# A change to a kernel

A Trainium2 kernel in raw Bass. Each change is traced through the code before it is run; then its result is given, and at the end why.

## The inputs

From the reference program:

~~~python
D_MODEL = 1024
BATCH = 1
SEQ = 512
DEPTH = 2
CONV_CH = D_MODEL // 2
CONV_WIDTH = 31
DIFF_HEADS = 4
DIFF_HEAD_DIM = (D_MODEL // 2) // DIFF_HEADS // 2
DIFF_QK = 2 * DIFF_HEADS * DIFF_HEAD_DIM
DIFF_V = DIFF_HEADS * 2 * DIFF_HEAD_DIM
ROPE_THETA = 500000.0
ROT_DIM = DIFF_HEAD_DIM // 4
GDN_HEADS = 4
GDN_HEAD_DIM = (D_MODEL // 2) // GDN_HEADS
GDN_W = GDN_HEADS * GDN_HEAD_DIM
GDN_CONV = 4
GDN_CHUNK = 64
FOX_HEADS = 4
FOX_HEAD_DIM = (D_MODEL // 2) // FOX_HEADS
FOX_W = FOX_HEADS * FOX_HEAD_DIM
Q_BLOCK = 128
D_FF = ((8 * D_MODEL + 3 * 256 - 1) // (3 * 256)) * 256
EVEN_IN = 2 * CONV_CH + 2 * DIFF_QK + DIFF_V
ODD_IN = 4 * GDN_W + 2 * GDN_HEADS + 3 * FOX_W + FOX_HEADS
MIX_W = CONV_CH + DIFF_V
kernel_name = 'hybrid_conformer_diffattn_gdn_fox'
~~~

The reference program's inputs, by name, type and shape:

~~~text
x: float32 [1, 512, 1024]
mix_norm_w: float32 [2, 1024]
ffn_norm_w: float32 [2, 1024]
final_norm_w: float32 [1024]
w_in_even: float32 [1, 1024, 2560]
conv_w: float32 [1, 31, 512]
conv_b: float32 [1, 512]
conv_ln_w: float32 [1, 512]
conv_ln_b: float32 [1, 512]
lambda_q1: float32 [1, 64]
lambda_k1: float32 [1, 64]
lambda_q2: float32 [1, 64]
lambda_k2: float32 [1, 64]
diff_subln_w: float32 [1, 128]
gdn_conv_w: float32 [1, 4, 1536]
w_in_odd: float32 [1, 1024, 3596]
gdn_a_log: float32 [1, 4]
gdn_dt_bias: float32 [1, 4]
gdn_norm_w: float32 [1, 128]
fox_forget_bias: float32 [1, 4]
w_out: float32 [2, 1024, 1024]
w_gate: float32 [2, 1024, 2816]
w_up: float32 [2, 1024, 2816]
w_down: float32 [2, 2816, 1024]
~~~

## The kernel

This version passes the check below. Parts that the changes do not touch are left out, as marked.

~~~python
import math
import numpy as np
import concourse.bass as bass
from concourse import mybir
P = 128
S = 512
D = 1024
NB = S // P
KD = D // P
FF = 2816
KF = FF // P
H = 4
TAPS, GTAPS = 31, 4
# ... lines 14 to 16 left out
T_OUT0 = T_IN0 + 20
# ... lines 18 to 42 left out
V_LNW = V_CONVB + 4
# ... lines 44 to 49 left out
V_PICK = V_STACK + 32
V_SPLIT = V_PICK + 16
N_VEC = V_SPLIT + 4
PICK_CUM, PICK_K, PICK_Q, PICK_FORGET = 0, 4, 8, 12
GROUPS, SHIFTS, TAP_STEPS = 4, 4, 6
# ... lines 55 to 62 stand in the diff
LEVELS = [1, 2, 4, 8, 16, 32, 64]
def odd_tile(e):
    return T_IN1 + e + (1 if e >= HEAD_TILE else 0)
STEP_Z1, STEP_Z6, STEP_W, STEP_V, STEP_O, STEP_S, STEP_B, STEP_N = 2, 13, 15, 16, 17, 18, 19, 20
def gdn_list(i):
    return [k for k in list(range(STEP_S + 1)) + [STEP_N, STEP_B] if not (i == NB - 1 and k == STEP_S) and not (i == 0 and k == STEP_W)]
def gdn_made(engine, i):
# ... lines 70 to 72 left out
    if engine == "act":
        return ["eg", "decay", "Z1", "Z2", "Z3", "Z4", "Z5", "T5", "Z6", "vn", "osq", "root", "normed"]
# ... lines 75 to 85 left out
def even_order():
    order = []
    order += [("v", 0), ("cw", 0), ("v", 1), ("cw", 1), ("v", 2), ("norm", 0), ("v", 3), ("norm_bc", 0), ("v_evac", 0), ("cw", 2)]
    order += [("qk", (0, part)) for part in range(4)] + [("qk_evac", 0), ("cw", 3)]
    order += [("qk", (1, 0)), ("qk", (1, 1)), ("rope", 0), ("qk", (1, 2)), ("qk", (1, 3)), ("qk_evac", 1)]
    for n, slot in enumerate(SLOTS):
        kind = slot[0]
        last = SLOTS[n - 1] if n else ("q", 1)
# ... lines 94 to 101 stand in the diff
            after[1].append(("diff_w", n - 2))
        if last[0] != "c":
            after[1].append(("lo", QK_TILE_1 + RING if not n else slot_tile(n - 1) + RING))
# ... lines 105 to 122 stand in the diff
                    order.append(("conv", (slot[1], part)))
            elif kind == "q":
                order.append(("qk", (slot[1], part)))
            else:
                order.append(("val_gate", (n, part)))
# ... lines 128 to 145 stand in the diff
        if c:
            order.append(("conv_lo", c - 1))
    return order + [("conv_lo", 3)]
PLAN = ("ktttttkatbtatbtttttattattbtbttababttatabttabtatbabatbattabeeooaeotaeebooteeooaeeooeaoabteettootbeeab"
# ... lines 150 to 154 left out
def odd_streams():
# ... lines 156 to 158 left out
    for e in range(12, 28):
        tiles += [("tile", (e, part)) for part in range(4)] + [("evac", e)]
        if e >= 24:
            tiles.append(("z_silu", e - 24))
# ... lines 163 to 165 left out
def odd_order():
    streams = {name: iter(items) for name, items in odd_streams().items()}
    order = [next(streams[name]) for name in PLAN]
# ... lines 169 to 197 left out
def build(nc, x_d, w_d, vec_d, row_d, const_d, rope_d, out_d):
# ... lines 199 to 204 left out
    def at(name, shape, dt, offset):
        t = nc.alloc_sbuf_tensor_at(name, [P] + list(shape), dt, offset=offset)
        return t, offset + (int(np.prod(shape)) * size[dt] + 31) // 32 * 32
# ... lines 208 to 217 left out
    squares, _ = at("squares", [4, S], f32, at_work)
# ... lines 219 to 223 left out
    AA, p = at("AA", [KF, 2, S], f32r, p)
# ... lines 225 to 237 left out
    ost, q = at("ost", [2, 16], f32, q)
    subw, q = at("subw", [1], f32, q)
# ... lines 240 to 252 left out
    gexp, q = at("gexp", [3, NB, H], f32, q)
    l2s, q = at("l2s", [NB, 8], f32, q)
    assert q <= at_A, (q, at_A)
    at_M = at_A + 8 * 2 * S * 4
# ... lines 257 to 269 stand in the diff
    wbuf, q = at("wbuf", [2, S], f32, q)
    ub0, q = at("ub0", [PAD + S + 2], f32, q)
    assert q <= at_A + 4 * 2 * S * 4
# ... lines 273 to 284 stand in the diff
    y_low, _ = at("y_low", [H, S], f32r, at_M)
    y_high, _ = at("y_high", [H, S], f32r, at_M + H * S * 4)
    ktok, q = at("ktok", [NB, H, P], f32, q)
    vtok, q = at("vtok", [NB, H, P], f32, q)
    at_z = q
    fbuf, _ = at("fbuf", [2, S], f32, at_z)
    FT, _ = at("FT", [2, NB, P], f32, at_z + 2 * S * 4)
    zT, q = at("zT", [H, S], f32, q)
    last_fox, _ = at("last_fox", [2, S], f32r, q)
# ... lines 294 to 297 left out
    cin, _ = at("cin", [S + GTAPS - 1], f32, at_A)
    hrow, _ = at("hrow", [S], f32, at_z)
# ... lines 300 to 306 left out
    G5, _ = at("G5", [5, H, P], f32, at_work)
    gbufs = [[G8[:, n] for n in range(6)], [G8[:, 6], G8[:, 7]] + [G5[:, n] for n in range(4)]]
    St_b = G5[:, 4]
    outT, _ = at("outT", [KD, S], f32, at_H)
    PS = nc.alloc_psum_tensor("PS", [P, 8, S], f32)
    ident, cums, ones = consts[:, 0], consts[:, 1], consts[:, 2]
# ... lines 313 to 316 left out
    def per_head(ap):
        return ap.unsqueeze(2).broadcast_to([P, H, P])
    def blk(b):
        return slice(b * P, (b + 1) * P)
# ... lines 321 to 331 left out
    def sem(name):
        if name not in sems:
            sems[name] = nc.alloc_semaphore(name)
        return sems[name]
# ... lines 336 to 346 left out
    gdn_mm, gdn_act, gdn_dve, gdn_pool = [[sem(f"gdn{n}_{e}") for n in range(2)] for e in ("products", "act", "dve", "pool")]
# ... lines 348 to 351 left out
    tile_used, evacuated = sem("tile_used"), sem("evacuated")
# ... lines 353 to 355 left out
    y_ready = sem("y_ready")
    down_done = sem("down_done")
    out_done = sem("out_done")
    dchain = sem("dve_chain")
    UNITS = [(h, i) for h in range(H) for i in range(NB)]
    FINAL = 4
# ... lines 362 to 369 stand in the diff
    block = nc.Block()
    block.__enter__()
    @block.sync
    def _(sp):
        def load_x(part):
            n0, n1 = X_PART.index(part), KD - X_PART[::-1].index(part)
            sp.dma_start(xT[:, n0:n1], x_d[:, n0:n1]).then_inc(x_loaded[part], 16)
# ... lines 377 to 384 left out
        sp.dma_start(first_raw[:, 0], w_d[2]).then_inc(first_loaded[0], 16)
        load_x(4)
        sp.dma_start(first_raw[:, 1], w_d[3]).then_inc(first_loaded[1], 16)
        sp.dma_start(consts[:, 0:3].rearrange("p a b -> p (a b)"), const_d[:, 0:3 * P]).then_inc(const_loaded, 16)
# ... lines 389 to 397 stand in the diff
                for g in range(GROUPS if c < 2 else GROUPS // 2):
                    sp.dma_start(dst[32 * sh:32 * sh + 32, g], ub[c % 2][32 * g:32 * g + 32, sh:sh + REP]).then_inc(sem(f"replicated{c}"), 16)
        for t in range(FIRST, UNROLLED):
            sp.wait_ge(hi_ready[raw_before(t) % RING], slot_round(raw_before(t)))
# ... lines 402 to 406 left out
            if t in REPLICATE_AFTER:
                replicate(REPLICATE_AFTER.index(t))
# ... lines 409 to 425 left out
    def _(pool):
        nc.gpsimd.memset(rstd[:], 0.0).then_inc(sem("warm_zero"), 1)
        def lo(t):
            pool.wait_ge(hi_ready[t % RING], slot_round(t))
            if t >= RING:
                pool.wait_ge(tile_used, t - RING + 1)
            nc.gpsimd.tensor_tensor(wring[:, t % RING, 1], raw[:, t % RAW], wring[:, t % RING, 0].bitcast(f32),
                                    ALU.subtract).then_inc(lo_ready[t % RING], 1)
# ... lines 434 to 439 left out
        for kind, a in odd_order():
            if kind == "gdn":
                i, b = a
                if b == 0:
                    pool.wait_ge(sem("tok_ready"), 8)
                    nc.gpsimd.tensor_tensor(vtok[:, i], vtok[:, i], per_head(beta[:, i]), ALU.mult).then_inc(gdn_pool[i % 2], 1)
                if b == STEP_V and i < NB - 1:
                    pool.wait_ge(gdn_mm[i % 2], gdn_count("pe", i, STEP_Z6))
                    nc.gpsimd.tensor_tensor(ktok[:, i], ktok[:, i], per_head(kscal[1][:, i]), ALU.mult).then_inc(gdn_pool[i % 2], 1)
    @block.scalar
    def _(act):
        def hi(t):
# ... lines 452 to 455 left out
            if t >= RING:
                act.wait_ge(tile_used, t - RING + 1)
            nc.scalar.activation(wring[:, t % RING, 0], raw_tile(t), ACT.Copy).then_inc(hi_ready[t % RING], 1)
        def feed_hi_(s, n):
            nc.scalar.activation(HH[:, n, 0], xT[:, n], ACT.Copy, scale=vcol(V_NORM + KD * s + n)).then_inc(feed_hi, 1)
        def feed_square(s, n):
# ... lines 462 to 465 left out
            nc.scalar.activation(squares[:, n % 4], xT[:, n], ACT.Square).then_inc(feed_sq, 1)
# ... lines 467 to 474 left out
        def ffn(s, tg, eg, last):
            g0 = KF * s
            with act.Fori(0, KF // 2) as r:
                for c in range(2):
# ... lines 479 to 481 left out
                    for u in range(2):
                        j = 2 * c + u
                        t = tg + RING + j
                        if u:
                            act.wait_ge(sem("ffn_mul"), done)
                            nc.scalar.activation(AA[:, bass.ds(r * 2 + c, 1), 0].rearrange("p a b -> p (a b)"),
                                                 ubuf[:, c], ACT.Copy).then_inc(sem("ffn_hi"), 1)
                        act.wait_ge(raw_loaded[t % RAW], r * (16 * RING // RAW) + raw_count(t))
                        act.wait_ge(tile_used, r * RING + (t - RING + 1))
                        nc.scalar.activation(wring[:, t % RING, 0], raw[:, t % RAW], ACT.Copy).then_inc(hi_ready[t % RING], 1)
            td = tg + 2 * KF
            whole = KF // RING - (1 if last else 0)
            with act.Fori(0, whole) as r:
                for j in range(RING):
                    t = td + RING + j
                    act.wait_ge(raw_loaded[t % RAW], r * (16 * RING // RAW) + raw_count(t))
                    act.wait_ge(tile_used, r * RING + (t - RING + 1))
                    nc.scalar.activation(wring[:, t % RING, 0], raw[:, t % RAW], ACT.Copy).then_inc(hi_ready[t % RING], 1)
# ... lines 500 to 502 left out
        nc.scalar.activation(z8[:].rearrange("p a b -> p (a b)"), rstd[:, 0:8 * NB], ACT.Copy).then_inc(sem("warm_act"), 1)
        act.wait_ge(vec_loaded, 16)
        for n in range(KD):
            act.wait_ge(x_loaded[X_PART[n]], 16)
            feed_hi_(0, n)
            if n < 2:
                act.wait_ge(raw_loaded[0] if n else sem("half_loaded"), 16)
                ins = nc.scalar.activation(wring[:, 0, 0, n * S:(n + 1) * S], raw[:, 0, n * S:(n + 1) * S], ACT.Copy)
# ... lines 511 to 516 left out
        def diff_exp(u):
            n = (u % NB + 1) * P
            for m in range(2):
                act.wait_ge(sem("diff_max"), u + 1)
                if u >= 2 and m == 0:
                    act.wait_ge(sem("diff_w"), u - 1)
# ... lines 523 to 536 stand in the diff
                nc.scalar.activation(mask16[:, 0], ident, ACT.Copy).then_inc(sem("mask16"), 1)
                nc.scalar.activation(mask16[:, 1], cmask, ACT.Copy).then_inc(sem("mask16"), 1)
            if kind == "v":
                hi(a + RING)
            elif kind == "norm":
# ... lines 542 to 547 left out
            elif kind == "gate_evac":
                c, m = SLOTS[a][1:]
                hi(slot_tile(a) + RING)
                if m:
                    act.wait_ge(evacuated, slot_tile(a) + 1)
# ... lines 553 to 570 stand in the diff
            elif kind == "ln_root":
                act.wait_ge(sem("ln_var"), 1)
                nc.scalar.activation(lst[:, 4:8], lst[:, 4:8], ACT.Sqrt).then_inc(sem("ln_root"), 1)
            elif kind == "conv_silu":
                act.wait_ge(sem("ln_scaled"), a + 1)
                nc.scalar.activation(ytmp[:, a], cacc[:, a], ACT.Silu, bias=vcol(V_LNB + a),
                                     scale=vcol(V_LNW + a)).then_inc(sem("y_tmp"), 1)
                act.wait_ge(sem("y_tmp"), a + 1)
                nc.scalar.activation(AA[:, 4 + a, 0], ytmp[:, a], ACT.Copy).then_inc(sem("y_hi"), 1)
            elif kind == "sub_root":
                g = slice(*SUB_COLS[a])
# ... lines 582 to 589 stand in the diff
            feed(1, n, E_OUT0)
            if n >= 4:
                hi(T_OUT0 + RING + n)
        norm_root(1)
# ... lines 594 to 599 left out
        def tok_copy(m):
            act.wait_ge(sem("tok_t"), m + 1)
            nc.scalar.activation((ktok, vtok)[m // 4][:, :, m % 4], PS[:, TOK_BANK[m]].rearrange("p (b c) -> p b c", b=NB),
                                 ACT.Copy).then_inc(sem("tok_ready"), 1)
        for e in range(12):
# ... lines 605 to 613 left out
            nc.scalar.activation(hbuf[:, e % 2], cin[:, 0:S], ACT.Copy, scale=vcol(V_GCONV + GTAPS * e)).then_inc(sem("first_tap"), 1)
# ... lines 615 to 622 left out
            dst = (qT[:, h], kT[:, h], sqb[:, e % 2])[e // 4]
            nc.scalar.activation(dst, hbuf[:, e % 2], ACT.Silu).then_inc(sem("gsilu"), 1)
            if e < 8:
# ... lines 626 to 628 left out
                nc.scalar.activation(sqb[:, e % 2], dst, ACT.Square).then_inc(sem("gsq"), 1)
            if e == 5:
# ... lines 631 to 633 left out
                nc.scalar.activation(beta[:], baf[:, :, 0:4], ACT.Exp, scale=-1.0).then_inc(sem("gate_exp"), 1)
# ... lines 635 to 637 left out
            if e == 7:
                nc.scalar.activation(pick[:], vec[:, V_PICK:V_PICK + 16], ACT.Copy).then_inc(sem("picked"), 1)
# ... lines 640 to 645 left out
        def gdn(i, k):
# ... lines 647 to 659 left out
            elif k == STEP_Z6 - 1:
                product(k)
                nc.scalar.activation(Tb[0:64, :, 0:64], hd(X)[0:64, :, 0:64], ACT.Copy).then_inc(made, 1)
            elif k == STEP_Z6:
                product(k)
                nc.scalar.activation(Zb[64:128, :, 0:64], hd(X)[64:128, :, 0:64], ACT.Copy).then_inc(made, 1)
            elif STEP_Z1 <= k < STEP_Z6 and (k - STEP_Z1) % 2 == 0:
                product(k)
                nc.scalar.activation(Zb, hd(X), ACT.Copy).then_inc(made, 1)
            elif k == STEP_V:
                product(k)
                nc.scalar.activation(Zb, hd(Y), ACT.Copy).then_inc(made, 1)
# ... lines 672 to 676 left out
            elif k == STEP_N:
                act.wait_ge(gdn_dve[st], gdn_count("dve", i, "ms"))
                nc.scalar.activation(ost[:, 0, 4 * i:4 * i + 4], ost[:, 0, 4 * i:4 * i + 4], ACT.Sqrt).then_inc(made, 1)
# ... lines 680 to 684 left out
        def fox_exp(u):
            n = fox_columns(u)
            act.wait_ge(sem("fox_max"), u + 1)
            nc.scalar.activation(fbuf[:, u % 2, 0:n], PS[:, u % 2, 0:n], ACT.Exp, bias=amax[:, 0, u % 2:u % 2 + 1],
                                 accum_out=asum[:, 0, u % 2:u % 2 + 1]).then_inc(sem("fox_exp"), 1)
# ... lines 690 to 697 left out
        for kind, a in odd_order():
# ... lines 699 to 715 left out
                nc.scalar.activation(y_high[:, :, blk(a)], qT[:, :, blk(a)], ACT.Copy).then_inc(sem("y_hi"), 1)
# ... lines 717 to 728 left out
    def _(dve):
        V = nc.vector
# ... lines 731 to 845 left out
        def rope_finish(j):
            dve.wait_ge(rope_loaded, 16)
            dve.wait_ge(sem("rope_mm"), j + 1)
            dst = qk[:, j // 2 + 4 * (j % 2)]
# ... lines 850 to 852 left out
            V.tensor_tensor(dst, dst, sqb[:, j % 2], ALU.add).then_inc(sem("qk_ready"), 1)
        def diff_max(u):
            n = (u % NB + 1) * P
            dve.wait_ge(sem("diff_s"), u + 1)
            bank = 4 + 2 * (u % 2)
            V.tensor_reduce(amax[:, u % 2], PS[:, bank:bank + 2, 0:n], AX.X, ALU.max, negate=True).then_inc(sem("diff_max"), 1)
        def diff_combine(u):
            n = (u % NB + 1) * P
            dve.wait_ge(sem("diff_exp"), 2 * u + 2)
# ... lines 862 to 864 left out
            if u >= 2:
                dve.wait_ge(sem("diff_t"), u - 1)
            V.scalar_tensor_tensor(wbuf[:, u % 2, 0:n], pbuf[:, u % 2, 1, 0:n], arec[:, u % 2, 1:2],
                                   pbuf[:, u % 2, 0, 0:n], ALU.mult, ALU.add).then_inc(sem("diff_w"), 1)
        def y_lo(k, chunk, src):
            dve.wait_ge(sem("y_hi"), k)
            V.tensor_tensor(AA[:, chunk, 1], src, AA[:, chunk, 0].bitcast(f32), ALU.subtract).then_inc(y_ready, 1)
# ... lines 872 to 877 left out
        for kind, a in even_order():
# ... lines 879 to 886 left out
            elif kind == "v_evac":
# ... lines 888 to 890 left out
                dve.wait_ge(tile_used, 4)
                for b in range(NB):
                    V.tensor_scalar(vtk[:, b], PS[:, b], rtok[:, b:b + 1], None, ALU.mult).then_inc(evacuated, 1)
            elif kind == "qk_evac":
                dve.wait_ge(tile_used, QK_TILE[a] + 1)
# ... lines 896 to 904 left out
            elif kind == "gate_evac":
                c, m = SLOTS[a][1:]
                dve.wait_ge(tile_used, slot_tile(a) + 1)
# ... lines 908 to 911 left out
            elif kind == "gate":
# ... lines 913 to 915 left out
                else:
                    dve.wait_ge(sem(f"replicated{a - 2}"), 16 * SHIFTS * GROUPS)
# ... lines 918 to 922 left out
            elif kind == "diff_w":
                diff_combine(a)
            elif kind == "tap":
# ... lines 926 to 928 left out
                if k == 0:
                    dve.wait_ge(sem("gated"), c + 1)
                    V.tensor_scalar(cacc[:, c], src, weight, vcol(V_CONVB + c), ALU.mult, ALU.add).then_inc(sem(f"direct{c}"), 1)
                else:
                    dve.wait_ge(sem(f"direct{c}"), k)
                    V.scalar_tensor_tensor(cacc[:, c], src, weight, cacc[:, c], ALU.mult, ALU.add).then_inc(sem(f"direct{c}"), 1)
            elif kind == "conv_evac":
                dve.wait_ge(sem("conv_mm"), a + 1)
                dve.wait_ge(sem(f"direct{a}"), DIRECT)
                V.tensor_tensor(cacc[:, a], cacc[:, a], PS[:, conv_bank(a)], ALU.add).then_inc(sem("conv_done"), 1)
# ... lines 939 to 945 stand in the diff
            elif kind == "ln_sq_add":
                dve.wait_ge(sem("ln_sq"), a + 1)
                if a > 1:
                    dve.wait_ge(sem("ln_sq_added"), a - 1)
                V.tensor_tensor(lnsq[:, 0], lnsq[:, 0], lnsq[:, a], ALU.add).then_inc(sem("ln_sq_added"), 1)
            elif kind == "ln_centre":
                dve.wait_ge(sem("ln_mean_mm"), 1)
                V.scalar_tensor_tensor(cacc[:, a], PS[:, LN_MEAN], -1.0 / 512, cacc[:, a], ALU.mult, ALU.add).then_inc(sem("ln_centred"), 1)
            elif kind == "ln_var":
                dve.wait_ge(sem("ln_var_mm"), 1)
                V.tensor_scalar(lst[:, 4:8], PS[:, LN_VAR, 0:4], 1.0 / 512, 1e-5, ALU.mult, ALU.add).then_inc(sem("ln_var"), 1)
            elif kind == "ln_rec":
                dve.wait_ge(sem("ln_root"), 1)
                V.reciprocal(lst[:, 4:8], lst[:, 4:8]).then_inc(sem("ln_rstd"), 1)
            elif kind == "ln_scale":
                dve.wait_ge(sem("ln_rstd_bc"), 1)
                V.tensor_tensor(cacc[:, a], cacc[:, a], PS[:, LN_BC], ALU.mult).then_inc(sem("ln_scaled"), 1)
            elif kind == "conv_lo":
# ... lines 964 to 971 stand in the diff
                g = slice(*SUB_COLS[a])
# ... lines 973 to 982 stand in the diff
        down(2, T_DN0, E_DN0)
        for t in range(T_IN1 + RING - LATE, T_IN1 + RING):
            lo(t)
        norm_finish(2, 7)
        def gates_1():
# ... lines 988 to 991 left out
            V.tensor_tensor(z8[:, :, 0:4], baf[:, :, 4:8], srow[:, 4:8].unsqueeze(1).broadcast_to([P, NB, 4]), ALU.add)
            link(V.scalar_tensor_tensor(z8[:, :, 4:8], baf[:, :, 8:12], -1.0, srow[:, 8:12].unsqueeze(1).broadcast_to([P, NB, 4]),
                                        ALU.mult, ALU.subtract))
            V.scalar_tensor_tensor(e8[:], z8[:], -1.0, z8[:], ALU.mult, ALU.min).then_inc(sem("gate_args"), 1)
        def gates_2():
            dve.wait_ge(sem("gate_exp"), 3)
            V.tensor_scalar(e8[:], e8[:], 1.0, None, ALU.add).then_inc(sem("gate_one"), 1)
            link(V.tensor_scalar(beta[:], beta[:], 1.0, None, ALU.add))
            link(V.reciprocal(beta[:], beta[:]))
        def gates_3():
            dve.wait_ge(sem("gate_ln"), 1)
            link(V.scalar_tensor_tensor(sp8[:], z8[:], 0.0, e8[:], ALU.max, ALU.add))
# ... lines 1004 to 1012 left out
        def delta_scalars():
# ... lines 1014 to 1020 left out
            V.tensor_tensor(pairs[:, 1], wanted, pairs[:, 0].bitcast(f32), ALU.subtract).then_inc(sem("pairs_ready"), 1)
        def spread_rows():
            dve.wait_ge(sem("pairs_t"), 1)
            V.tensor_tensor(rows[:], over_heads(PS[:, ROWS_BANK, 0:P]), per_head(vec[:, V_SPLIT:V_SPLIT + 4]), ALU.mult).then_inc(sem("rows_ready"), 1)
        dve.wait_ge(sem("cin_zero"), 1)
        for e in range(12):
            bank = e % 4
            dve.wait_ge(tile_used, odd_tile(e) + 1)
            if e:
                dve.wait_ge(sem("gconv_done"), e)
            V.tensor_tensor(cin[:, GTAPS - 1:], PS[:, bank], rstd[:], ALU.mult).then_inc(evacuated, 1)
# ... lines 1032 to 1045 left out
            if e == HEAD_TILE - 1:
                dve.wait_ge(tile_used, T_IN1 + HEAD_TILE + 1)
# ... lines 1048 to 1054 left out
            if e == 9:
                gates_4()
                dve.wait_ge(sem("l2_mm"), 8)
                V.tensor_scalar(l2s[:].rearrange("p a b -> p (a b)"), PS[:, 7, 0:32], 1e-6, None, ALU.add).then_inc(sem("l2_ms"), 1)
# ... lines 1059 to 1153 left out
        def rest(kind, a):
# ... lines 1155 to 1164 left out
            elif kind == "gy_lo":
                dve.wait_ge(sem("y_hi"), 8 + a + 1)
                V.tensor_tensor(y_low[:, :, blk(a)], qT[:, :, blk(a)], y_high[:, :, blk(a)].bitcast(f32), ALU.subtract).then_inc(y_ready, 1)
        for kind, a in odd_order():
# ... lines 1169 to 1184 left out
    def _(pe):
        def mm(out, lhsT, rhs, start=True, stop=True):
            return nc.tensor.matmul(out, lhsT, rhs, start=start, stop=stop)
# ... lines 1188 to 1196 left out
        def stationary(t, e, src, feed=None):
# ... lines 1198 to 1204 left out
            last.then_inc(tile_used, 1)
        def moving(t0, j, e0):
# ... lines 1207 to 1214 left out
            last.then_inc(tile_used, 1)
        def token_sum(out, src, start=True, stop=True):
            return mm(out, src, ones[:, 0:1], start, stop)
        def spread(out, col):
            return mm(out, col.to_broadcast([P, P]), ident)
        def norm_stats(s, bank):
            pe.wait_ge(ssq_done, 7 * (s + 1))
            for b in range(NB):
                last = token_sum(PS[:, bank, b:b + 1], ssq[:, blk(b)])
            last.then_inc(norm_sum, 1)
        def norm_spread(s, bank):
            pe.wait_ge(norm_tok, s + 1)
            for b in range(NB):
                last = spread(PS[:, bank, blk(b)], rtok[:, b:b + 1])
            last.then_inc(norm_bc, 1)
        def diff_scores(u):
            h, i = UNITS[u]
            n = (i + 1) * P
            if u >= 2:
                pe.wait_ge(sem("diff_exp"), 2 * (u - 1))
            for m in range(2):
                bank = 4 + 2 * (u % 2) + m
                part = slice(64 * m, 64 * m + 64)
                mm(PS[:, bank, 0:n], qk[part, h, blk(i)], qk[part, 4 + h, 0:n], True, False)
            for m in range(2):
                bank = 4 + 2 * (u % 2) + m
                last = mm(PS[:, bank, blk(i)], mask16[:, 0], mask16[:, 1], False, True)
            last.then_inc(sem("diff_s"), 1)
        def transpose_w(u, src, bank):
            h, i = UNITS[u]
# ... lines 1245 to 1253 stand in the diff
                pe.wait_ge(evacuated, 4)
                return
            before = SLOTS[n - 2]
            if before[0] == "g":
# ... lines 1258 to 1260 left out
            else:
                pe.wait_ge(sem("conv_done"), before[1] + 1)
        def tile_part(t, bank, part):
            for k in (2 * part, 2 * part + 1):
                last = product(PS[:, bank], wpair(t % RING, blk(k)), (HH[:, k, 0], HH[:, k, 1]), k == 0, k == KD - 1)
            if part == 3:
                last.then_inc(tile_used, 1)
        pe.wait_ge(sem("warm_zero"), 1)
        for n in range(WARM):
            mm(PS[:, 6], rstd[:, 0:P], rstd[:]).then_inc(sem("warm_mm"), 1)
        for kind, a in even_order():
            if kind == "v":
# ... lines 1273 to 1284 left out
                last.then_inc(tile_used, 1)
# ... lines 1286 to 1288 left out
            elif kind == "norm_bc":
                norm_spread(0, 7)
                pe.wait_ge(sem("lam_prod"), 2)
                mm(PS[:, 6, 0:2], ones[0:64, :], lam[0:64, 0:2]).then_inc(sem("lam_sum"), 1)
            elif kind == "qk":
                j, part = a
# ... lines 1295 to 1299 left out
            elif kind == "val_gate":
                n, part = a
# ... lines 1302 to 1305 left out
            elif kind == "conv":
                c, part = a
                if part == 0:
                    bank_free(SLOTS.index(("c", c)))
                    pe.wait_ge(sem("filter"), c + 1)
                    pe.wait_ge(sem(f"replicated{c}"), 16 * SHIFTS * GROUPS)
                src = replicas[c]
                for r in (2 * part, 2 * part + 1):
                    for g in range(GROUPS):
                        last = mm(PS[32 * g:32 * g + 32, conv_bank(c)], cw[:, (GROUPS * c + g) * TAP_STEPS + r], src[:, g, 4 * r:4 * r + S],
                                  r == 0, r == TAP_STEPS - 1)
                if part == TAP_STEPS // 2 - 1:
                    last.then_inc(sem("conv_mm"), 1)
            elif kind == "rope":
                pe.wait_ge(rope_loaded, 16)
                pe.wait_ge(evacuated, QK_TILE[a] + 1)
                mm(PS[:, QK_BANK[a]], rope[:, 2 * S:], hbuf[:, a % 2]).then_inc(sem("rope_mm"), 1)
# ... lines 1323 to 1327 left out
                diff_scores(a)
            elif kind == "diff_t":
                pe.wait_ge(sem("diff_w"), a + 1)
                if a:
# ... lines 1332 to 1348 stand in the diff
            elif kind == "ln_bc":
                pe.wait_ge(sem("ln_rstd"), 1)
# ... lines 1351 to 1371 stand in the diff
                    arrived(T_OUT0 + n)
# ... lines 1373 to 1379 stand in the diff
        for n, k in [(n, k) for k in (4, 5) for n in range(RING)] + [(n, k) for n in range(RING) for k in (6, 7)]:
            pe.wait_ge(y_ready, k + 1)
            last = product(PS[:, n], wpair((T_OUT0 + n) % RING, blk((k + 4) % KD)), (AA[:, k, 0], AA[:, k, 1]), False, k == KD - 1)
            if k == KD - 1:
                last.then_inc(tile_used, 1)
        for n in range(RING, KD):
            arrived(T_OUT0 + n)
            pe.wait_ge(evacuated, E_OUT0 + n - 3)
            for k in range(KD):
                last = product(PS[:, n % 4], wpair((T_OUT0 + n) % RING, blk((k + 4) % KD)), (AA[:, k, 0], AA[:, k, 1]), k == 0, k == KD - 1)
            last.then_inc(tile_used, 1)
        def ffn(s, tg, eg, norm):
# ... lines 1392 to 1397 left out
            with pe.Fori(1, KF // 2) as r:
                for j in range(RING):
                    t = tg + j
                    slot = t % RING
                    pe.wait_ge(hi_ready[slot], r + slot_round(t))
                    pe.wait_ge(lo_ready[slot], r + slot_round(t))
# ... lines 1404 to 1406 left out
                    last.then_inc(tile_used, 1)
            td = tg + 2 * KF
            pe.wait_ge(evacuated, eg + 2 * KF)
            for k in range(RING):
# ... lines 1411 to 1414 left out
                last.then_inc(tile_used, 1)
            with pe.Fori(1, KF // RING) as r:
                for j in range(RING):
# ... lines 1418 to 1424 left out
                    last.then_inc(tile_used, 1)
# ... lines 1426 to 1429 left out
            for n in range(KD):
                for k in rest:
                    last = product(PS[:, n], wpair((td + k) % RING, blk(n)), (AA[:, k, 0], AA[:, k, 1]), False, k == KF - 1)
                    if n == KD - 1:
                        last.then_inc(tile_used, 1)
# ... lines 1435 to 1451 left out
        for k in range(KD):
            for e in range(2):
# ... lines 1454 to 1457 left out
                if k == KD - 1:
                    last.then_inc(tile_used, 1)
# ... lines 1460 to 1603 left out
        for kind, a in odd_order():
# ... lines 1605 to 1658 left out
def kernel(x, mix_norm_w, ffn_norm_w, final_norm_w, w_in_even, conv_w, conv_b, conv_ln_w, conv_ln_b,
# ... lines 1660 to 1693 left out
    taps = np.zeros((SHIFTS * TAP_STEPS, 512), np.float32)
# ... lines 1695 to 1697 left out
    taps = taps.reshape(TAP_STEPS, SHIFTS, 4 * GROUPS, 32).transpose(1, 3, 2, 0).reshape(P, 4 * GROUPS * TAP_STEPS)
    kind, block, head = np.arange(P) % 64 // 16, np.arange(P) % 16 // 4, np.arange(P) % 4
# ... lines 1700 to 1720 left out
~~~

## The check

Each version is built for the chip and then run in the instruction-level simulator with its race detector on. The run must end, and the outputs must be finite and agree with the reference within bounds. A version can fail by a data race, a semaphore race, a deadlock, NaN or inf, wrong values, a read of memory that it has not written, or a refusal by the build. The simulator fills memory that was never written with NaN and refuses most reads of bytes that still belong to an earlier tile. The race detector takes semaphore waits and drains, with what follows from them, as order. Queue order serves between TensorE's matmuls and transposes, except in the row-tile case below; on another engine it does not order a compute instruction's write after an earlier compute instruction's read, whatever the distance. It also counts as data races, when nothing orders them, two engines on one PSUM bank and 32-partition quadrant, reads included; two matmuls from different row tiles of one tiling mode into one bank and quadrant; and two Pool instructions in which different Q7 cores both read or both write the same 16 partitions, the cores being counted from each operand's start partition. A wait on an engine's compute instruction covers its earlier compute instructions. Most reads of SBUF or PSUM bytes last written under another tensor's name are refused, padding included.

## Change 1, to the kernel above

~~~diff
--- before.py
+++ after.py
@@ -55,8 +55,8 @@
 FIRST_DIRECT = SHIFTS * TAP_STEPS
 DIRECT = TAPS - FIRST_DIRECT
 V_DIRECT = V_CONVW + 4 * GROUPS * TAP_STEPS
-TAP_SLOTS = ((3, 4, 5, 6, 7, 8, 8), (9, 10, 11, 12, 13, 14, 14), (12, 13, 14, 15, 15, 16, 16), (16, 16, 16, 17, 17, 17, 17))
-REPLICATE_AFTER = (13, 19, 23, 24)
+TAP_SLOTS = ((3, 4, 4, 5, 5, 7, 8), (8, 9, 9, 10, 10, 13, 13), (13, 13, 14, 14, 15, 15, 15), (16, 16, 16, 16, 17, 17, 17))
+REPLICATE_AFTER = (13, 17, 21, 24)
 UNROLLED = 28
 PAD, REP = TAPS - 1, S + 4 * TAP_STEPS - 4
 LAG = 6
@@ -94,8 +94,10 @@
         after = [[], [], [], []]
         if last[0] == "q":
             after[0].append(("rope", last[1]))
-        if last[0] == "g" and last[2] == 1:
+        if last[0] == "g" and last[2] == 1 and last[1] < 3:
             after[0].append(("gate", last[1]))
+        if 4 <= n < 17:
+            after[0].append(("diff_v", n - 4))
         if 3 <= n < 17:
             after[1].append(("diff_t", n - 3))
         if 2 <= n < 17:
@@ -105,18 +107,20 @@
         if 1 <= n < 17:
             after[2].append(("diff_s", n - 1))
             after[3].append(("diff_m", n - 1))
-        if n in (6, 10, 14):
-            after[2].append(("diff_v", (n - 6) // 4))
         if n == 16:
-            after[3] += [("sub_sum", 0), ("sub_ms", 0), ("sub_root", 0), ("sub_rec", 0)]
+            after[0] += [("sub_ms", 0), ("sub_root", 0)]
+            after[1] += [("sub_rec", 0)]
+            after[2] += [("sub_mul", 0), ("sub_mul", 1)]
         if n == 17:
-            after[0] += [("diff_t", 14), ("diff_w", 15), ("sub_bc", 0)]
-            after[1] += [("sub_mul", 0), ("sub_bc", 1), ("sub_hi", 0)]
-            after[2] += [("diff_t", 15), ("sub_mul", 1), ("sub_lo", 0), ("sub_hi", 1), ("sub_bc", 2)]
-            after[3] += [("diff_v", 3), ("sub_mul", 2), ("sub_hi", 2), ("sub_lo", 1)]
+            after[0] += [("diff_v", 13), ("diff_t", 14), ("sub_t", 0)]
+            after[1] += [("diff_w", 15), ("sub_hi", 0), ("sub_t", 1), ("sub_mul", 2)]
+            after[2] += [("sub_lo", 0), ("ln_sum", 0), ("sub_hi", 1)]
         taps = [("tap", (c, k)) for c in range(4) for k in range(DIRECT) if TAP_SLOTS[c][k] == n]
-        for part in range(3):
-            after[part] += taps[part * len(taps) // 3:(part + 1) * len(taps) // 3]
+        if kind == "q":
+            after[0] += taps
+        else:
+            for part in range(3):
+                after[part] += taps[part * len(taps) // 3:(part + 1) * len(taps) // 3]
         for part in range(4):
             if kind == "c":
                 if part < TAP_STEPS // 2:
@@ -128,18 +132,20 @@
             if part < 3 or n < 17:
                 order += after[part]
         order.append({"c": ("conv_evac", slot[1]), "q": ("qk_evac", slot[1]), "g": ("gate_evac", n)}[kind])
-        if kind == "c" and slot[1]:
+        if kind == "c" and 0 < slot[1] < 3:
             order.append(("ln_add", slot[1]))
+        if slot == ("q", 6):
+            order.append(("replicate", 2))
         if slot == ("g", 3, 1):
-            order.append(("replicate", 2))
-        if slot == ("c", 1):
+            order.append(("gate", 3))
             order.append(("replicate", 3))
-    order += after[3]
-    order += [("sub_lo", 2), ("ln_sum", 0)] + [("ln_centre", c) for c in range(4)]
-    order += [("out_heads", (0, 0, 2)), ("sub_sum", 1), ("out_heads", (0, 2, 3)), ("sub_ms", 1), ("sub_root", 1), ("sub_rec", 1),
-              ("ln_sq_add", 1), ("ln_sq_add", 2), ("out_heads", (1, 0, 3)), ("ln_sq_add", 3), ("sub_bc", 3), ("sub_mul", 3), ("sub_hi", 3),
-              ("sub_lo", 3), ("ln_var_sum", 0), ("out_heads", (2, 0, 3)), ("ln_var", 0), ("ln_root", 0), ("ln_rec", 0), ("ln_bc", 0),
-              ("out_heads", (3, 0, 3))]
+    order += [("diff_t", 15), ("diff_v", 14), ("ln_sum", 1), ("sub_lo", 1)] + [("ln_centre", c) for c in range(4)]
+    order += [("out_heads", (2, 0, 1)), ("out_heads", (3, 0, 1)), ("diff_v", 15), ("sub_t", 2), ("sub_hi", 2), ("out_heads", (2, 1, 2)),
+              ("out_heads", (3, 1, 2)), ("ln_sq_add", 1), ("ln_sq_add", 2), ("sub_ms", 1), ("sub_root", 1), ("out_heads", (0, 0, 2)),
+              ("ln_sq_add", 3), ("sub_rec", 1), ("sub_mul", 3), ("sub_lo", 2), ("out_heads", (1, 0, 2)), ("ln_var_sum", 0), ("sub_t", 3),
+              ("sub_hi", 3)]
+    order += [("out_heads", (n, 2, 3)) for n in range(4)]
+    order += [("ln_var", 0), ("ln_root", 0), ("ln_rec", 0), ("sub_lo", 3), ("ln_bc", 0)]
     order += [("out_heads", (n, 3, 4)) for n in range(4)]
     for c in range(4):
         order += [("ln_scale", c), ("conv_silu", c)]
@@ -257,13 +263,14 @@
     q = at_M
     rope, q = at("rope", [2 * S + P], f32, q)
     ub1, q = at("ub1", [PAD + S + 2], f32, q)
-    ln_total, _ = at("ln_total", [S], f32, q)
     reps, q = at("reps", [GROUPS, REP], f32, q)
     cacc, q = at("cacc", [4, S], f32, q)
     qk, q = at("qk", [8, S], f32, q)
     vtk, q = at("vtk", [NB, S], f32, q)
     first_raw, _ = at("first_raw", [FIRST - RAW, TILE], f32, q)
-    WT, q = at("WT", [2, NB, S], f32, q)
+    WT, q = at("WT", [2, NB, P], f32, q)
+    osq, q = at("osq", [P], f32, q)
+    reps_b, q = at("reps_b", [GROUPS, REP], f32, q)
     assert q <= TOP, (q, TOP)
     q = at_A
     pbuf, q = at("pbuf", [2, 2, S], f32, q)
@@ -273,12 +280,12 @@
     ub = (ub0, ub1)
     cw, _ = at("cw", [4 * GROUPS * TAP_STEPS, 32], f32, at_A + 4 * 2 * S * 4)
     reps3, q = at("reps3", [GROUPS, REP], f32, at_H)
-    reps2, _ = at("reps2", [GROUPS, REP], f32, q)
-    replicas = (reps, reps, reps2, reps3)
+    replicas = (reps, reps_b, reps, reps3)
     ytmp, q = at("ytmp", [4, S], f32, q)
     lnsq, q = at("lnsq", [4, S], f32, q)
+    ln_total, q = at("ln_total", [S], f32, q)
     assert q <= at_H + 32768
-    oT, osq = qk[:, 0:H], qk[:, H:2 * H]
+    oT = qk[:, 0:H]
     q = at_M
     qT, q = at("qT", [H, S], f32, q)
     kT, q = at("kT", [H, S], f32, q)
@@ -362,8 +369,8 @@
     QK_BANK = [4, 5] + [2 + n % 2 for n, s in enumerate(SLOTS) if s[0] == "q"]
     QK_TILE = [T_IN0 + 4, T_IN0 + 5] + [slot_tile(n) for n, s in enumerate(SLOTS) if s[0] == "q"]
     DIFF_T, DIFF_V = 0, 1
-    SUB_BANK, SUB_STAT = (5, 4, 5, 7), (4, 6)
-    LN_MEAN, LN_VAR, LN_BC = 4, 5, 4
+    SUB_BANK = (5, 4, 5, 7)
+    LN_MEAN, LN_VAR, LN_BC = 6, 4, 6
     SUB_COLS = ((0, 12), (12, 16))
     ROWS_BANK = 7
     TOK_BANK = (4, 5, 4, 5, 4, 5, 6, 7)
@@ -389,9 +396,9 @@
         sp.dma_start(rowv[0:1, :], row_d).then_inc(small_loaded, 16)
         def replicate(c):
             sp.wait_ge(sem("gated"), c + 1)
-            if c == 1:
+            if c == 2:
                 sp.wait_ge(sem("conv_mm"), 1)
-            elif c >= 2:
+            elif c == 3:
                 sp.wait_ge(tile_used, T_OUT0)
             dst = replicas[c]
             for sh in range(SHIFTS):
@@ -523,14 +530,13 @@
                 nc.scalar.activation(pbuf[:, u % 2, m, 0:n], PS[:, 4 + 2 * (u % 2) + m, 0:n], ACT.Exp,
                                      bias=amax[:, u % 2, m:m + 1],
                                      accum_out=asum[:, u % 2, m:m + 1]).then_inc(sem("diff_exp"), 1)
-        def wt_copy(u, sem_t, sem_c, dst, bank, sem_pv):
-            h, i = UNITS[u]
-            act.wait_ge(sem(sem_t), u + 1)
-            if h >= 2 and i == 0:
-                act.wait_ge(sem(sem_pv), h - 1)
-            nc.scalar.activation(dst[:, h % 2, 0:i + 1, blk(i)],
-                                 PS[:, bank, 0:(i + 1) * P].rearrange("p (j c) -> p j c", c=P),
-                                 ACT.Copy).then_inc(sem(sem_c), 1)
+        def weights_copy(u):
+            i = u % NB
+            act.wait_ge(sem("diff_t"), u + 1)
+            if u >= 2:
+                act.wait_ge(sem("diff_pv"), u - 1)
+            nc.scalar.activation(WT[:, u % 2, 0:i + 1], PS[:, DIFF_T, 0:(i + 1) * P].rearrange("p (j c) -> p j c", c=P),
+                                 ACT.Copy).then_inc(sem("diff_wt"), 1)
         for kind, a in even_order():
             if kind == "qk" and a == (0, 0):
                 act.wait_ge(sem("masks_loaded"), 16)
@@ -553,18 +559,23 @@
                     nc.scalar.activation(sqb[:, c % 2], sqb[:, c % 2], ACT.Sigmoid).then_inc(sem("gate_sig"), 1)
             elif kind == "replicate":
                 act.wait_ge(sem("gated"), a + 1)
-                act.wait_ge(tile_used, T_OUT0)
+                if a == 2:
+                    act.wait_ge(sem("conv_mm"), 1)
+                else:
+                    act.wait_ge(tile_used, T_OUT0)
                 for sh in range(SHIFTS):
                     for g in range(GROUPS // 2, GROUPS):
                         nc.scalar.dma_start(replicas[a][32 * sh:32 * sh + 32, g], ub[a % 2][32 * g:32 * g + 32, sh:sh + REP]).then_inc(sem(f"replicated{a}"), 16)
             elif kind == "diff_m":
                 diff_exp(a)
             elif kind == "diff_t":
-                wt_copy(a, "diff_t", "diff_wt", WT, DIFF_T, "diff_pv")
+                weights_copy(a)
             elif kind == "diff_v":
                 act.wait_ge(sem("diff_pv"), a + 1)
-                nc.scalar.activation(oT[:, a], PS[:, DIFF_V], ACT.Copy)
-                nc.scalar.activation(osq[:, a], PS[:, DIFF_V], ACT.Square).then_inc(sem("diff_osq"), 1)
+                h, i = UNITS[a]
+                nc.scalar.activation(oT[:, h, blk(i)], PS[:, DIFF_V, 0:P], ACT.Copy)
+                nc.scalar.activation(osq[:], PS[:, DIFF_V, 0:P], ACT.Square,
+                                     accum_out=ost[:, 0, a:a + 1]).then_inc(sem("diff_osq"), 1)
             elif kind == "ln_centre":
                 act.wait_ge(sem("ln_centred"), a + 1)
                 nc.scalar.activation(lnsq[:, a], cacc[:, a], ACT.Square).then_inc(sem("ln_sq"), 1)
@@ -582,8 +593,12 @@
                 act.wait_ge(sem("stat_ms"), a + 1)
                 nc.scalar.activation(ost[:, 0, g], ost[:, 0, g], ACT.Sqrt).then_inc(sem("stat_root"), 1)
             elif kind == "sub_hi":
-                act.wait_ge(sem("y_scaled"), a + 1)
-                nc.scalar.activation(AA[:, a, 0], oT[:, a], ACT.Copy).then_inc(sem("y_hi"), 1)
+                act.wait_ge(sem("y_turned"), a + 1)
+                if a < 2:
+                    act.wait_ge(sem("diff_w"), 15 + a)
+                elif a == 2:
+                    act.wait_ge(sem("diff_t"), H * NB)
+                nc.scalar.activation(AA[:, a, 0], PS[:, SUB_BANK[a]], ACT.Copy, scale=subw[:]).then_inc(sem("y_hi"), 1)
         for n in range(KD):
             if n < 4:
                 hi(T_OUT0 + RING + n)
@@ -939,7 +954,7 @@
             elif kind == "ln_add":
                 dve.wait_ge(sem("conv_done"), a + 1)
                 if a == 1:
-                    dve.wait_ge(sem("conv_mm"), 2)
+                    dve.wait_ge(tile_used, T_OUT0)
                 else:
                     dve.wait_ge(sem("ln_added"), a - 1)
                 V.tensor_tensor(ln_total[:], cacc[:, 0] if a == 1 else ln_total[:], cacc[:, a], ALU.add).then_inc(sem("ln_added"), 1)
@@ -964,8 +979,8 @@
                 y_lo(5 + a, 4 + a, ytmp[:, a])
             elif kind == "sub_ms":
                 g = slice(*SUB_COLS[a])
-                dve.wait_ge(sem("stat_mm"), a + 1)
-                V.tensor_scalar(ost[:, 0, g], PS[:, SUB_STAT[a], g], 1.0 / P, 1e-6, ALU.mult, ALU.add).then_inc(sem("stat_ms"), 1)
+                dve.wait_ge(sem("diff_osq"), SUB_COLS[a][1])
+                V.tensor_scalar(ost[:, 0, g], ost[:, 0, g], 1.0 / P, 1e-6, ALU.mult, ALU.add).then_inc(sem("stat_ms"), 1)
                 if a == 0:
                     link(V.tensor_scalar(subw[:], vcol(V_SUBLN), 1.0 - LAMBDA_INIT, None, ALU.mult))
             elif kind == "sub_rec":
@@ -973,10 +988,13 @@
                 dve.wait_ge(sem("stat_root"), a + 1)
                 V.reciprocal(ost[:, 1, g], ost[:, 0, g]).then_inc(sem("stat_rec"), 1)
             elif kind == "sub_mul":
-                dve.wait_ge(sem("stat_bc"), a + 1)
-                V.scalar_tensor_tensor(oT[:, a], oT[:, a], subw[:], PS[:, SUB_BANK[a]], ALU.mult, ALU.mult).then_inc(sem("y_scaled"), 1)
+                dve.wait_ge(sem("stat_rec"), 1 + a // 3)
+                rows_ = oT[:, a].rearrange("p (b c) -> p b c", c=P)
+                V.tensor_tensor(rows_, rows_, per_head(ost[:, 1, NB * a:NB * (a + 1)]), ALU.mult).then_inc(sem("y_scaled"), 1)
             elif kind == "sub_lo":
-                y_lo(a + 1, a, oT[:, a])
+                dve.wait_ge(sem("y_hi"), a + 1)
+                V.scalar_tensor_tensor(AA[:, a, 1], PS[:, SUB_BANK[a]], subw[:], AA[:, a, 0].bitcast(f32),
+                                       ALU.mult, ALU.subtract).then_inc(y_ready, 1)
         out_proj(1, T_OUT0, E_OUT0)
         norm_finish(1, 7)
         ffn(0, T_GU0, E_GU0, False)
@@ -1245,9 +1263,10 @@
             for j in range(i + 1):
                 last = nc.tensor.transpose(PS[:, bank, blk(j)], src[:, u % 2, blk(j)], ident)
             return last
-        def weighted_values(h, wt, v, bank):
-            for j in range(NB):
-                last = mm(PS[:, bank, j * P:S], v[:, j, blk(h)], wt[:, h % 2, j, j * P:S], j == 0, j == NB - 1)
+        def weighted_values(u):
+            h, i = UNITS[u]
+            for j in range(i + 1):
+                last = mm(PS[:, DIFF_V, 0:P], WT[:, u % 2, j], vtk[:, j, blk(h)], j == 0, j == i)
             return last
         def bank_free(n):
             if n < 2:
@@ -1332,17 +1351,21 @@
                     pe.wait_ge(sem("diff_wt"), a)
                 transpose_w(a, wbuf, DIFF_T).then_inc(sem("diff_t"), 1)
             elif kind == "diff_v":
-                pe.wait_ge(sem("diff_wt"), NB * (a + 1))
+                pe.wait_ge(sem("diff_wt"), a + 1)
                 if a:
                     pe.wait_ge(sem("diff_osq"), a)
-                weighted_values(a, WT, vtk, DIFF_V).then_inc(sem("diff_pv"), 1)
+                weighted_values(a).then_inc(sem("diff_pv"), 1)
             elif kind == "ln_sum":
-                pe.wait_ge(sem("ln_added"), 3)
-                pe.wait_ge(sem("y_scaled"), 2)
-                mm(PS[:, LN_MEAN], ones, ln_total[:]).then_inc(sem("ln_mean_mm"), 1)
+                if a == 0:
+                    pe.wait_ge(sem("ln_added"), 2)
+                    pe.wait_ge(sem("diff_exp"), 2 * H * NB)
+                    mm(PS[:, LN_MEAN], ones, ln_total[:], True, False)
+                else:
+                    pe.wait_ge(sem("conv_done"), 4)
+                    mm(PS[:, LN_MEAN], ones, cacc[:, 3], False, True).then_inc(sem("ln_mean_mm"), 1)
             elif kind == "ln_var_sum":
                 pe.wait_ge(sem("ln_sq_added"), 3)
-                pe.wait_ge(sem("y_scaled"), 3)
+                pe.wait_ge(y_ready, 2)
                 for b in range(NB):
                     last = token_sum(PS[:, LN_VAR, b:b + 1], lnsq[:, 0, blk(b)])
                 last.then_inc(sem("ln_var_mm"), 1)
@@ -1351,21 +1374,14 @@
                 for b in range(NB):
                     last = spread(PS[:, LN_BC, blk(b)], lst[:, 4 + b:5 + b])
                 last.then_inc(sem("ln_rstd_bc"), 1)
-            elif kind == "sub_sum":
-                heads_ = range(3) if a == 0 else (3,)
-                pe.wait_ge(sem("diff_osq"), heads_[-1] + 1)
-                pe.wait_ge(sem("diff_exp"), 30 + 2 * a)
-                for h in heads_:
-                    for b in range(NB):
-                        last = token_sum(PS[:, SUB_STAT[a], 4 * h + b:4 * h + b + 1], osq[:, h, blk(b)])
-                last.then_inc(sem("stat_mm"), 1)
-            elif kind == "sub_bc":
-                pe.wait_ge(sem("stat_rec"), 1 + a // 3)
+            elif kind == "sub_t":
+                pe.wait_ge(sem("y_scaled"), a + 1)
+                pe.wait_ge(sem("diff_exp"), 30 if a < 3 else 32)
                 if a == 2:
-                    pe.wait_ge(sem("y_scaled"), 1)
+                    pe.wait_ge(y_ready, 1)
                 for b in range(NB):
-                    last = spread(PS[:, SUB_BANK[a], blk(b)], ost[:, 1, 4 * a + b:4 * a + b + 1])
-                last.then_inc(sem("stat_bc"), 1)
+                    last = nc.tensor.transpose(PS[:, SUB_BANK[a], blk(b)], oT[:, a, blk(b)], ident)
+                last.then_inc(sem("y_turned"), 1)
             elif kind == "out_heads":
                 n, k0, k1 = a
                 if k0 == 0:
@@ -1373,7 +1389,7 @@
                     if n == 0:
                         pe.wait_ge(sem("diff_wt"), H * NB)
                     elif n == 1:
-                        pe.wait_ge(sem("diff_osq"), H)
+                        pe.wait_ge(sem("diff_osq"), H * NB)
                 for k in range(k0, k1):
                     pe.wait_ge(y_ready, k + 1)
                     product(PS[:, n], wpair((T_OUT0 + n) % RING, blk((k + 4) % KD)), (AA[:, k, 0], AA[:, k, 1]), k == 0, False)
~~~

### Trace

1. Hunks in order.
   - `TAP_SLOTS`, `REPLICATE_AFTER`: direct-tap positions and SP replication points.
   - `even_order`: `diff_v` per unit, `sub_sum`/`sub_bc` replaced by `sub_t`, gate 3 moved up, new tail.
   - SBUF: `WT` becomes [2,4,128]; new `osq`, `reps_b`; `ln_total` moves to `at_H`; `replicas = (reps, reps_b, reps, reps3)`.
   - Banks: LN_MEAN and LN_BC 6, LN_VAR 4; `SUB_STAT` gone.
   - SP and ACT `replicate`: conditions changed for copies 2 and 3.
   - ACT: `weights_copy`, `diff_v` with `accum_out` into `ost`, `sub_hi` from PSUM.
   - DVE: `ln_add`, `sub_ms`, `sub_mul`, `sub_lo`.
   - PE: `weighted_values`, two-part `ln_sum`, `ln_var_sum`, `sub_t`, `out_heads`.

2. Space. `WT` was 16384 bytes. Now WT 4096 + osq 512 + reps_b 4*532*4 = 8512 gives 13120, so the M region shrinks. At `at_H`: 8512 + 8192 + 8192 + 2048 = 26944, below 32768. Both asserts hold.

3. Does `reps_b` clobber `first_raw`, which starts at WT's offset? The DMA waits `gated >= 2`. Gate 1 follows gate tiles whose PE work follows tiles 2 and 3 in queue order, and those tiles needed their hi and lo parts. The readers are ordered before it. Every [32-partition, g] block of `reps_b` is filled for all 532 columns, so conv 1 reads no foreign bytes.

4. `reps` serves c=0 and c=2. Both issuers wait `conv_mm >= 1` for c=2, after conv 0's last matmul. Copy 3 waits `tile_used >= T_OUT0`, which frees HH under `reps3`. SP sends 8 DMAs and ACT 8: 16*16 increments, the amount conv waits for.

5. Slot positions. `SLOTS` is left out, but constraints place it. Scores for heads 1, 2, 3 come at n=5, 9, 13, so q3, q5, q7 precede them. Old `replicate 3` followed c1 and needed all tiles used, which suggests g31 at 14 and c1, c2, c3 at 15, 16, 17. Taps of c=0 end at 8, so c0 is at 8 or later. That fits g11 at 5, c0 at 8, g21 at 10, q6 at 11, q7 at 12.
   - With this, gate 1 is first in `after[0]` of slot 6, ahead of c=1's taps at 8.
   - g11's tile is 11; ACT's `hi` there asks for tile 15, loaded before SP stops in `replicate(1)` after 17.
   - Gate 2 falls in slot 11 before ACT's `replicate 2` at the end of q6. Taps c=2 start at 13.
   - Gate 3 is issued right after g31's evacuation, with c=1's taps ended at 13.
   The exact list is unseen; the printed numbers agree with it.

6. Attention products. Transposed `WT[:, u%2, j]` is [key, query], `vtk[:, j, blk(h)]` is [key, dim], so the matmul gives [query, dim]. For u=0, i=0 one matmul runs with start and stop both true; for u=15, j runs 0..3. `weights_copy` writes blocks 0..i, exactly those read. For u=2 it waits `diff_pv >= 1`, the read by unit 0 of the same slot. PE's unit a waits `diff_wt >= a+1` and `diff_osq >= a`, so bank 1 has been read.

7. Does `oT[:, h, blk(i)]`, a part of `qk`, destroy queries still wanted? Only unit (h,i) reads that block. Its scores precede exp, `diff_w`, `diff_t`, `diff_wt` and `diff_pv` of the unit, which ACT waits for. The write is ordered. `osq` is rewritten each unit, but `diff_pv` carries PE's wait on the previous `diff_osq`.

8. Statistics. Column a = 4h+i of `ost` receives the sum over dims, one value per token. `sub_ms 0` waits 12, `sub_ms 1` waits 16, matching `SUB_COLS`. ACT writing column 12 beside DVE on 0..11 touches other bytes. `sub_mul` broadcasts [P,4] to [P,4,128]; heads 0..2 wait `stat_rec >= 1`, head 3 waits 2. After the transpose partitions are dims, so `scale=subw[:]` applies the right weight. `subw` precedes `y_scaled` on DVE, which reaches ACT through `y_turned`.

9. Is AA overwritten too early? AA chunk 0 is `pbuf[0]`, last read by unit 14: `diff_w >= 15`. Chunk 1 is `pbuf[1]`, unit 15: `diff_w >= 16`. Chunk 2 is `wbuf`: `diff_t >= 16`. Chunk 3 holds `ub0`; `sub_hi 3` has only `y_turned`. PE awaited `replicated2` in conv 2 before transpose 3, and DVE's c=2 taps precede `sub_mul 3`, which `y_scaled >= 4` covers. Closed.

10. Banks. `sub_t` 0 and 1 use 5 and 4 after `diff_exp >= 30`, unit 14's end; the exps followed the maxes. `sub_t 2` reuses 5 after `y_ready >= 1`, `sub_lo 0`'s read. Bank 4 becomes LN_VAR after `y_ready >= 2`. Bank 6 waits `diff_exp >= 32`; its accumulation stays open across other-bank work only, and the Trainium skill limits a first matmul's clearing to its own bank. `sub_t 3` on bank 7 waits 32. `ln_bc` reuses 6 after `ln_rstd`, later on DVE than `ln_centre`.

11. `out_heads` now starts with n=2 and 3, banks last used by the convolutions. `ln_sum 1` on PE has waited `conv_done >= 4`. n=0 waits `diff_wt` 16 and n=1 waits `diff_osq` 16. Each n gets k=0, 1, 2, 3 once, in order, with start at k=0.

12. `ln_add 1` waits `tile_used >= T_OUT0`, so HH is free under `ln_total`. The mean is (c0+c1+c2) plus c3 added by the second matmul; c3's `conv_done` precedes it, and `ln_centre` overwrites after `ln_mean_mm`.

13. Tail deadlock walk. PE `diff_t 15` needs `diff_w` 16, DVE slot 17. ACT copies it, then `diff_v 14`, the squares, `diff_v 15`, `sub_hi 2`. DVE goes `sub_lo 1`, centres, two adds, `sub_ms 1`, the third add, `sub_rec 1`, `sub_mul 3`, `sub_lo 2`. PE's `sub_t 3` then runs, ACT `sub_hi 3` precedes `ln_root`, DVE `ln_rec` precedes `sub_lo 3`, and PE's last heads wait 4. `y_ready` and `y_hi` rise in head order. No cycle.

14. Forecast: no fault appears in printed lines. The riskiest new access is ACT's write of `oT` into live `qk`, closed by `act.wait_ge(sem("diff_pv"), a + 1)`. The remaining doubt is slot order in `SLOTS` and the left-out gate waits.

Verdict before the run: it passes the check (chance of passing: 85 in 100).

### Result

The version passed the check. It also gave the right result on a Trainium2 chip.

## Why change 1 passed

A near version failed with a data race:

~~~text
RaceCondition: Single-core race (core 0)
WRITE(AA_60) without proper synchronization with prior op READ(pbuf_96) which is DVE instruction #215, but this WRITE is only synchronized with DVE instructions through #208.
[cut]
~~~

From that version to this one:

~~~diff
--- before.py
+++ after.py
@@ -574,6 +574,6 @@
                 act.wait_ge(sem("diff_pv"), a + 1)
                 h, i = UNITS[a]
-                nc.scalar.activation(oT[:, h, blk(i)], PS[:, DIFF_V, blk(a % 2)], ACT.Copy)
-                nc.scalar.activation(osq[:], PS[:, DIFF_V, blk(a % 2)], ACT.Square,
+                nc.scalar.activation(oT[:, h, blk(i)], PS[:, DIFF_V, 0:P], ACT.Copy)
+                nc.scalar.activation(osq[:], PS[:, DIFF_V, 0:P], ACT.Square,
                                      accum_out=ost[:, 0, a:a + 1]).then_inc(sem("diff_osq"), 1)
             elif kind == "ln_centre":
@@ -595,4 +595,8 @@
             elif kind == "sub_hi":
                 act.wait_ge(sem("y_turned"), a + 1)
+                if a < 2:
+                    act.wait_ge(sem("diff_w"), 15 + a)
+                elif a == 2:
+                    act.wait_ge(sem("diff_t"), H * NB)
                 nc.scalar.activation(AA[:, a, 0], PS[:, SUB_BANK[a]], ACT.Copy, scale=subw[:]).then_inc(sem("y_hi"), 1)
         for n in range(KD):
@@ -1263,5 +1267,5 @@
             h, i = UNITS[u]
             for j in range(i + 1):
-                last = mm(PS[:, DIFF_V, blk(u % 2)], WT[:, u % 2, j], vtk[:, j, blk(h)], j == 0, j == i)
+                last = mm(PS[:, DIFF_V, 0:P], WT[:, u % 2, j], vtk[:, j, blk(h)], j == 0, j == i)
             return last
         def bank_free(n):
@@ -1349,6 +1353,6 @@
             elif kind == "diff_v":
                 pe.wait_ge(sem("diff_wt"), a + 1)
-                if a >= 2:
-                    pe.wait_ge(sem("diff_osq"), a - 1)
+                if a:
+                    pe.wait_ge(sem("diff_osq"), a)
                 weighted_values(a).then_inc(sem("diff_pv"), 1)
             elif kind == "ln_sum":
~~~

The easiest place to break is `sub_hi`, which now writes `AA[:, a, 0]` straight from PSUM. By the declared shapes, starting from `at_A`, one AA chunk is 2 × 512 × 4 = 4096 bytes, so chunks 0 and 1 lie on `pbuf[0]` and `pbuf[1]`.

The near version lacks the `diff_w` wait. Its message names a write of AA against a DVE read of pbuf, instruction 215, with order only through 208. It does not name the unit; the pair is likely `sub_hi 1` and unit 15's `diff_combine`. `sub_t 1` waits `y_scaled` 2, made by `("sub_mul", 1)` in slot 16, while `("diff_w", 15)` comes in slot 17, later on DVE. Unit 14's `diff_w` precedes slot 16's `sub_mul`, so chunk 0 was already covered.

`act.wait_ge(sem("diff_w"), 15 + a)` asks 16 for a = 1, the count after unit 15's read of pbuf. Deciding rule, from the check and the message: a wait on an engine's compute instruction covers that engine's earlier compute instructions, not its later ones. The skill pages agree that engines run in parallel and meet only through semaphores.

The trace in hindsight. One line of step 1 is false: the `replicate` conditions changed for copies 1 (SP drops its `conv_mm` wait) and 2, while copy 3 still waits `tile_used`, as before. Step 9 decided it: "Chunk 1 is `pbuf[1]`, unit 15: `diff_w >= 16`" is the wait whose absence the near run punished. It did not note that for chunk 0 the wait is redundant, since unit 14's `diff_w` already precedes `sub_mul 0`. Step 14 ranked the `oT` write as riskiest, not this one. Step 5 rests on a guess at the left-out `SLOTS`, steps 3 and 11 partly on left-out gate code and `conv_bank`; the pass settles those doubts for this order.

To carry over. When a change moves a producer so that its write into an aliased buffer follows an earlier semaphore, check that the wait covers the last reader of the old name, by counting that reader's place in its own engine's order.
